# A change to a kernel

A Trainium2 kernel in Tile for eight cores. Each change is traced through the code before it is run; then its result is given, and at the end why.

## The inputs

From the reference program:

~~~python
D_MODEL = 1024
BATCH = 1
SEQ = 1024
DEPTH = 2
HEAD_DIM = 64
N_HEADS_A = D_MODEL // (2 * HEAD_DIM)
N_HEADS_B = D_MODEL // (2 * HEAD_DIM)
N_HEADS_C = D_MODEL // (2 * HEAD_DIM)
A_WIDTH = N_HEADS_A * HEAD_DIM
B_WIDTH = N_HEADS_B * HEAD_DIM
HYB_IN = 3 * A_WIDTH + 3 * B_WIDTH + N_HEADS_B
DIFF_QK = 2 * N_HEADS_C * HEAD_DIM
DIFF_V = N_HEADS_C * 2 * HEAD_DIM
D_FF = 2816
CONV_WIDTH = 3
ROPE_THETA = 10000.0
DILATED_PATTERNS = ((128, 1), (512, 4), (2048, 16))
BLOCK_Q = 128
NORM_EPS = 1e-6
SUBLN_EPS = 1e-5
N_EVEN = (DEPTH + 1) // 2
N_ODD = DEPTH // 2
kernel_name = "hybrid_dilated_fox_diffattn_convglu"
_drawn_inputs = setup_float32
def setup_float32(seed: int = 0) -> dict:
    key = jax.random.key(0)
    ks = jax.random.split(key, 20)
    nrm = lambda k, shape, fan_in: jax.random.normal(k, shape, jnp.float32) * fan_in ** -0.5
    return {
        "x": jax.random.normal(ks[0], (BATCH, SEQ, D_MODEL), jnp.float32),
        "attn_norm": 1.0 + 0.02 * jax.random.normal(ks[1], (DEPTH, D_MODEL), jnp.float32),
        "ffn_norm": 1.0 + 0.02 * jax.random.normal(ks[2], (DEPTH, D_MODEL), jnp.float32),
        "final_norm": 1.0 + 0.02 * jax.random.normal(ks[3], (D_MODEL,), jnp.float32),
        "hyb_w_in": nrm(ks[4], (N_EVEN, D_MODEL, HYB_IN), D_MODEL),
        "hyb_b_f": 2.0 + 0.5 * jax.random.normal(ks[5], (N_EVEN, N_HEADS_B), jnp.float32),
        "hyb_w_out": nrm(ks[6], (N_EVEN, A_WIDTH + B_WIDTH, D_MODEL), A_WIDTH + B_WIDTH),
        "diff_w_qkv": nrm(ks[7], (N_ODD, D_MODEL, 2 * DIFF_QK + DIFF_V), D_MODEL),
        "diff_lambda": 0.1 * jax.random.normal(ks[8], (N_ODD, 4, HEAD_DIM), jnp.float32),
        "diff_subln": 1.0 + 0.02 * jax.random.normal(ks[9], (N_ODD, 2 * HEAD_DIM), jnp.float32),
        "diff_w_out": nrm(ks[10], (N_ODD, DIFF_V, D_MODEL), DIFF_V),
        "ffn_w_up": nrm(ks[11], (DEPTH, D_MODEL, 2 * D_FF), D_MODEL),
        "ffn_conv_w": nrm(ks[12], (DEPTH, CONV_WIDTH, D_FF), CONV_WIDTH),
        "ffn_conv_b": 0.01 * jax.random.normal(ks[13], (DEPTH, D_FF), jnp.float32),
        "ffn_w_down": nrm(ks[14], (DEPTH, D_FF, D_MODEL), D_FF),
    }
def setup_float32(seed=0):
    import zlib
    import numpy as np
    out = dict(_drawn_inputs(seed))
    spreads = {}
    factors = {'final_norm': 9.043, 'diff_subln': 13.402, 'ffn_conv_b': 7.332}
    for name, (base, spread) in spreads.items():
        noise = np.random.default_rng([zlib.crc32(name.encode()), seed]).standard_normal(out[name].shape)
        drawn = base * np.exp(spread * noise) if base else spread * noise
        out[name] = __import__('jax').numpy.asarray(drawn.astype(out[name].dtype))
    for name, factor in factors.items():
        out[name] = (out[name] * factor).astype(out[name].dtype)
    return out
def setup_inputs():
    return {k: jnp.asarray(v).astype(jnp.bfloat16) for k, v in setup_float32(0).items()}
~~~

## The kernel

This version passes the check below.

~~~python
import math
import ml_dtypes
import numpy as np
from concourse import bass, mybir
AF = mybir.ActivationFunctionType
OP = mybir.AluOpType
AX = mybir.AxisListType
BF = mybir.dt.bfloat16
F32 = mybir.dt.float32
I32 = mybir.dt.int32
ds = bass.ds
P = 128
D = 1024
S = 1024
H = 512
FF = 2816
FC = 352
G8 = [list(range(8))]
NEG = -1e30
MT = (128, 128, 96)
def input_shard_spec():
    ax = ("core_a", "core_b", "hbm")
    return {
        "hyb_b_f": (None, ax),
        "ffn_conv_w": (None, None, ax),
        "ffn_conv_b": (None, ax),
    }
def _bf(a):
    return np.asarray(a, np.float32).astype(ml_dtypes.bfloat16)
def _consts():
    i = np.arange(P)
    ident = np.eye(P, dtype=np.float32)
    best = None
    for m in range(128, 256):
        a = m / 128.0
        v2 = float(_bf(math.log(2) / a))
        v3 = float(_bf(math.log(3) / a))
        e = max(abs(a * v2 - math.log(2)), abs(a * v3 - math.log(3)))
        if best is None or e < best[0]:
            best = (e, a, v2, v3)
    _, a, v2, v3 = best
    rot = np.zeros((P, P), np.float32)
    for b in (0, 64):
        for m in range(32):
            rot[b + m + 32, b + m] = -1.0
            rot[b + m, b + m + 32] = 1.0
    causq = np.where(i[None, :] <= i[:, None], 0.0, NEG)
    caust = np.where(i[None, :] >= i[:, None], 0.0, NEG)
    ones = np.ones((P, P), np.float32)
    def mult(delta, t2, t3):
        c = ((delta >= 0) & (delta <= 128)).astype(int)
        c = c + ((delta >= 0) & (delta <= 512) & (delta % 4 == 0))
        c = c + ((delta >= 0) & (delta % 16 == 0))
        return np.select([c == 0, c == 1, c == 2], [NEG, 0.0, t2], t3)
    x = np.arange(1024)
    mtab = mult(i[:, None] + 896 - x[None, :], a * v2, a * v3)
    lct = mult(x[None, :] - i[:, None], v2, v3)
    cb = np.concatenate([ident, a * ident, rot, causq, caust, ones, mtab, lct], axis=1)
    negu = np.where(i[:, None] <= i[None, :], -1.0, 0.0)
    cf = np.concatenate([negu, -ones], axis=1).astype(np.float32)
    inv = 1.0 / (10000.0 ** (np.arange(0, 64, 2, dtype=np.float32) / 64))
    ang = np.arange(S, dtype=np.float32)[:, None] * inv[None, :].astype(np.float32)
    ang = np.concatenate([ang, ang], axis=-1).T
    rope = np.concatenate([np.cos(ang), np.sin(ang)], axis=1)
    return _bf(cb), cf, _bf(rope)
def kernel(tc, ins, outs):
    nc = tc.nc
    V, A, T, SP, GP = nc.vector, nc.scalar, nc.tensor, nc.sync, nc.gpsimd
    out = outs[0]
    cbn, cfn, ropen = _consts()
    cb_d = nc.inline_tensor(cbn, name="cb_tab")
    cf_d = nc.inline_tensor(cfn, name="cf_tab")
    rope_d = nc.inline_tensor(ropen, name="rope_tab")
    pid = SP.partition_id()
    from contextlib import ExitStack
    with ExitStack() as ctx:
        cp = ctx.enter_context(tc.sbuf_pool(name="const", bufs=1))
        wp = ctx.enter_context(tc.sbuf_pool(name="weights", bufs=1))
        sp = ctx.enter_context(tc.sbuf_pool(name="work", bufs=2))
        pp = ctx.enter_context(tc.psum_pool(name="ps", bufs=8))
        def PS(dt=F32):
            return pp.tile([P, 512 if dt == F32 else 1024], dt, tag="ps", name="ps")
        def w2k(dt=F32, n=512, name="t2k"):
            return sp.tile([P, n], dt, tag="t2k", bufs=6, name=name)
        def small(shape, dt=F32, name="sm"):
            return sp.tile(shape, dt, tag="sm_" + name, bufs=3, name=name)
        def dep(later, earlier):
            tc.add_manual_dep(
                later.ins, earlier.ins.name,
                mybir.DependencyInfo(mybir.DependencyClass.Sync, mybir.DependencyReason.DATA),
                reason="pace load",
            )
        xt = []
        for hf in range(2):
            x_ = sp.tile([P, 4, D], BF, tag="nt", bufs=4, name="x")
            xt += [x_[:, t, :] for t in range(4)]
        for t in range(4):
            SP.dma_start(out=xt[t], in_=ins["x"][0, t * P:(t + 1) * P, :])
        cb = cp.tile([P, cbn.shape[1]], BF, name="cb")
        SP.dma_start(out=cb[:, 0:768], in_=cb_d[:, 0:768])
        ident, aident, rot = cb[:, 0:128], cb[:, 128:256], cb[:, 256:384]
        causq, caust, ones = cb[:, 384:512], cb[:, 512:640], cb[:, 640:768]
        mtab, lct = cb[:, 768:1792], cb[:, 1792:2816]
        W0 = wp.tile([P, 8, 385], BF, tag="wqkv", name="w0")
        w_in = ins["hyb_w_in"][0]
        for s_ in (0, 3, 1, 4, 2, 5):
            pos = (s_ % 3) * 2 + s_ // 3
            SP.dma_start(out=W0[:, :, pos * 64:pos * 64 + 64],
                         in_=w_in[:, ds(pid * 64 + s_ * 512, 64)].rearrange("(k p) c -> p k c", p=P))
        SP.dma_start(out=W0[:, :, 384:385], in_=w_in[:, ds(pid + 3072, 1)].rearrange("(k p) c -> p k c", p=P))
        vrow = cp.tile([64, P], BF, name="vrow")
        V.memset(vrow[:], 0.0)
        SP.dma_start(out=vrow[0:16, :], in_=ins["attn_norm"][:].rearrange("l (k c) -> (l k) c", c=P))
        SP.dma_start(out=vrow[16:32, :], in_=ins["ffn_norm"][:].rearrange("l (k c) -> (l k) c", c=P))
        for l in range(2):
            for t in range(3):
                r = 32 + l * 12 + t * 4
                SP.dma_start(out=vrow[r:r + 3, 0:MT[t]], in_=ins["ffn_conv_w"][l, :, t * P:t * P + MT[t]])
                SP.dma_start(out=vrow[r + 3:r + 4, 0:MT[t]], in_=ins["ffn_conv_b"][l:l + 1, t * P:t * P + MT[t]])
        SP.dma_start(out=vrow[56:57, :], in_=ins["diff_subln"][:, :])
        cf = cp.tile([P, 256], F32, name="cf")
        SP.dma_start(out=cf[:], in_=cf_d[:, :])
        cosT = [cp.tile([P, S], BF, tag="cos", name="cos0"), None]
        sinT = [cp.tile([P, S], BF, tag="sin", name="sin0"), None]
        GP.memset(cosT[0][64:128, :], 1.0)
        GP.memset(sinT[0][64:128, :], 0.0)
        SP.dma_start(out=cosT[0][0:64, :], in_=rope_d[:, 0:S])
        SP.dma_start(out=sinT[0][0:64, :], in_=rope_d[:, S:2 * S])
        for t in range(4, 8):
            SP.dma_start(out=xt[t], in_=ins["x"][0, t * P:(t + 1) * P, :])
        bfb = cp.tile([P, 1], BF, name="bfb")
        SP.dma_start(out=bfb[:], in_=ins["hyb_b_f"][:, :].to_broadcast([P, 1]))
        SP.dma_start(out=cb[:, 768:], in_=cb_d[:, 768:])
        xown = cp.tile([P, D], BF, name="xown")
        xh = ins["x"][0].rearrange("(h t) d -> h t d", h=2)
        for hf in range(2):
            SP.dma_start(out=xown[hf * 64:hf * 64 + 64, :], in_=ins["x"][0, ds(pid * 64 + hf * H, 64), :])
        vcol = cp.tile([P, 64], F32, name="vcol")
        pv = PS(BF)
        T.transpose(pv[:, 0:64], vrow[:, :], ident[0:64, 0:64])
        V.tensor_copy(vcol[:], pv[:, 0:64])
        cvh = cp.tile([P, 24], F32, name="cvh")
        V.tensor_scalar(cvh[:], vcol[:, 32:56], 0.5, None, OP.mult)
        def rsqrt(dst, src, scale, eps, n, post=1.0):
            ms = small([P, n], F32, f"rs_m{n}")
            y = small([P, n], F32, f"rs_y{n}")
            a = small([P, n], F32, f"rs_a{n}")
            V.tensor_scalar(ms[:], src, scale, eps, OP.mult, OP.add)
            V.tensor_scalar(y[:].bitcast(I32), ms[:].bitcast(I32), -0.5, 1597463007.0, OP.mult, OP.add)
            for it in range(3):
                last = it == 2
                V.tensor_tensor(a[:], y[:], y[:], OP.mult)
                V.scalar_tensor_tensor(a[:], a[:], -0.5, ms[:], OP.mult, OP.mult)
                if last and post != 1.0:
                    V.scalar_tensor_tensor(y[:], a[:], 1.5, y[:], OP.add, OP.mult)
                    V.tensor_scalar(dst, y[:], post, None, OP.mult)
                else:
                    V.scalar_tensor_tensor(dst if last else y[:], a[:], 1.5, y[:], OP.add, OP.mult)
        def fold(w, g0):
            for k in range(8):
                V.tensor_scalar(w(k), w(k), vcol[:, g0 + k:g0 + k + 1], None, OP.mult)
        Wo = [None, None]
        Wu = [None, None]
        Wd = [None, None]
        Wq1 = None
        def load_wo(l, after):
            w = wp.tile([P, 8, D], BF, tag="wo", name=f"wo{l}")
            Wo[l] = w
            for q in range(4):
                if l == 0:
                    for a in range(2):
                        i = SP.dma_start(
                            out=w[a * 64:a * 64 + 64, 2 * q:2 * q + 2, :],
                            in_=ins["hyb_w_out"][0, a * 512 + q * 128:a * 512 + q * 128 + 128, :].rearrange("(r p) c -> p r c", p=64))
                        if after is not None:
                            dep(i, after)
                else:
                    i = SP.dma_start(
                        out=w[:, 2 * q:2 * q + 2, :],
                        in_=ins["diff_w_out"][0, q * 256:q * 256 + 256, :].rearrange("(r p) c -> p r c", p=P))
                    if after is not None:
                        dep(i, after)
        def load_wu(l, after):
            w = wp.tile([P, 8, 2 * FC], BF, tag="wu", name=f"wu{l}")
            Wu[l] = w
            src = ins["ffn_w_up"][l].rearrange("(k p) f -> p k f", p=P)
            for q in range(2):
                for a in range(2):
                    i = SP.dma_start(out=w[:, 4 * q:4 * q + 4, a * FC:(a + 1) * FC],
                                     in_=src[:, 4 * q:4 * q + 4, ds(pid * FC + a * FF, FC)])
                    if after is not None:
                        dep(i, after)
            fold(lambda k: w[:, k, :], 16 + 8 * l)
        def load_wd(l, afters):
            pieces = []
            for r in range(8):
                w = wp.tile([P, 3, D], BF, tag=f"wd{r}", name=f"wd{l}_{r}")
                i = SP.dma_start(out=w[:, 0:2, :], in_=ins["ffn_w_down"][l, r * FC:r * FC + 256, :].rearrange("(t p) c -> p t c", p=P))
                j = SP.dma_start(out=w[0:96, 2, :], in_=ins["ffn_w_down"][l, r * FC + 256:r * FC + 352, :])
                if afters is not None:
                    dep(i, afters[r * len(afters) // 8])
                    dep(j, afters[r * len(afters) // 8])
                pieces.append(w)
            Wd[l] = pieces
        QK = [sp.tile([P, S], BF, tag=f"qk{i}", bufs=1, name=f"qk{i}") for i in range(4)]
        for i in range(4):
            GP.memset(QK[i][64:128, :], 0.0)
        for i in (2, 3):
            GP.memset(QK[i][64:66, :], 1.0)
        GP.memset(QK[1][96:98, :], 1.0)
        def proj_half(l, hf, mov, stat, wcol, vext, nv):
            c0 = hf * H
            marks = []
            for w in range(2):
                ps = PS()
                for k in range(8):
                    m = T.matmul(ps[:], lhsT=wcol(k, w), rhs=mov(k), start=(k == 0), stop=(k == 7))
                marks.append(m)
                qc = sp.tile([P, H], BF, tag="qc", bufs=2, name="qc")
                qs = sp.tile([P, H], BF, tag="qs", bufs=2, name="qs")
                V.tensor_tensor(qc[:], ps[:], cosT[l][:, c0:c0 + H], OP.mult)
                V.tensor_tensor(qs[:], ps[:], sinT[l][:, c0:c0 + H], OP.mult)
                p2 = PS()
                T.matmul(p2[:], lhsT=ident, rhs=qc[:], start=True, stop=False)
                T.matmul(p2[:], lhsT=rot, rhs=qs[:], start=False, stop=True)
                for u in range(2):
                    A.activation(QK[2 * w + u][0:64, c0:c0 + H], p2[64 * u:64 * u + 64, :], AF.Copy, scale=0.125 if w == 0 else 1.0)
            for tp in range(2):
                ps = PS()
                pv_ = ps[:].rearrange("p (u c) -> p u c", u=2)
                for u in range(2):
                    for k in range(8):
                        T.matmul(pv_[:, u, 0:vext], lhsT=stat(2 * tp + u, k), rhs=nv(k)[0][2], start=(k == 0), stop=(k == 7))
                yield 4 * hf + 2 * tp, pv_
        def s_pass(hf, u, kr, dil, nmst):
            q, kk = QK[u], QK[2 + u]
            npc = hf + 1
            mx = small([P, 4, 2], F32, "mx")
            for ii in range(4):
                i = 4 * hf + ii
                for pc in range(npc):
                    k0 = pc * H
                    n = min(H, (i + 1) * P - k0)
                    diag = (k0 + n == (i + 1) * P) and not dil
                    ps = PS()
                    T.matmul(ps[:, 0:n], lhsT=q[0:kr, i * P:(i + 1) * P], rhs=kk[0:kr, k0:k0 + n], start=True, stop=not diag)
                    if diag:
                        T.matmul(ps[:, n - P:n], lhsT=ident, rhs=causq, start=False, stop=True)
                    if dil:
                        dump = sp.tile([P, H], BF, tag="dump", bufs=1, name="dump")
                        o = k0 - P * i + 896
                        V.tensor_tensor_reduce(dump[:, 0:n], ps[:, 0:n], mtab[:, o:o + n], 1.0, -3e38, OP.add, OP.max, mx[:, ii, pc:pc + 1])
                    else:
                        V.reduce_max(mx[:, ii, pc:pc + 1], ps[:, 0:n], axis=AX.X)
            if npc == 2:
                V.tensor_tensor(mx[:, :, 0], mx[:, :, 0], mx[:, :, 1], OP.max)
            mst = small([P, 4, 2], BF, "mst")
            V.tensor_scalar(mst[:, :, 0], mx[:, :, 0], -1.0, None, OP.mult)
            V.scalar_tensor_tensor(mst[:, :, 1], mx[:, :, 0], -1.0, mst[:, :, 0], OP.mult, OP.subtract)
            ps = PS()
            for ii in range(4):
                T.matmul(ps[64:66, ii * P:(ii + 1) * P], lhsT=mst[:, ii, :], rhs=ident, start=True, stop=True)
            V.tensor_copy(q[64:66, hf * H:(hf + 1) * H], ps[64:66, :])
        def st_pass(hf, u, kr, dil):
            q, kk = QK[u], QK[2 + u]
            pts = []
            for j in range(4 * hf + 4):
                q0 = max(j * P, hf * H)
                n = (hf + 1) * H - q0
                ps = PS()
                diag = j >= 4 * hf
                T.matmul(ps[:, 0:n], lhsT=kk[0:kr, j * P:(j + 1) * P], rhs=q[0:kr, q0:q0 + n], start=True, stop=not (dil or diag))
                if dil:
                    T.matmul(ps[:, 0:n], lhsT=aident, rhs=lct[:, q0 - j * P:q0 - j * P + n], start=False, stop=True)
                elif diag:
                    T.matmul(ps[:, 0:P], lhsT=ident, rhs=caust, start=False, stop=True)
                pt = sp.tile([P, H], BF, tag="pt", bufs=10, name="pt")
                A.activation(pt[:, H - n:H], ps[:, 0:n], AF.Exp)
                pts.append(pt)
            return pts
        def pv(hf, pts, i, dst, vsl):
            ii = i - 4 * hf
            for j in range(i + 1):
                m = T.matmul(dst, lhsT=pts[j][:, ii * P:(ii + 1) * P], rhs=vsl(j), start=(j == 0), stop=(j == i))
            return m
        def transpose_out(osb, scale):
            pt_ = PS(BF)
            for ii in range(4):
                T.transpose(pt_[:, ii * P:(ii + 1) * P], osb[:, ii, :], ident)
            o = sp.tile([P, H], BF, tag="ot", bufs=2, name="ot")
            if scale is None:
                A.activation(o[:], pt_[:, 0:H], AF.Copy)
            else:
                A.activation(o[:], pt_[:, 0:H], AF.Copy, scale=scale)
            return o
        def bcast_send(dst, src, **pat):
            with tc.collective(replica_groups=G8, shared_outs=[dst], sems=1) as cc:
                (recv,) = cc.sems
                inc = cc.remote_dma_broadcast_einops(dst, src, remote_sem=recv, **pat)
                cc.wait_inc(recv, inc, acquire=[dst])
        hres = [[None, None] for _ in range(5)]
        def outproj(l, hf, oin):
            ps = PS()
            pv_ = ps[:].rearrange("p (c t) -> p c t", c=8)
            for c in range(8):
                for r in range(8):
                    m = T.matmul(pv_[:, c, :], lhsT=Wo[l][:, r, c * P:(c + 1) * P], rhs=oin[:, r, :], start=(r == 0), stop=(r == 7 and l == 1))
                if l == 0:
                    T.matmul(pv_[:, c, :], lhsT=xown[:, c * P:(c + 1) * P], rhs=ident[:, hf * 64:hf * 64 + 64], start=False, stop=True)
            return ps, m
        def down(l, hf, ain):
            ps = PS()
            pv_ = ps[:].rearrange("p (c t) -> p c t", c=8)
            for c in range(8):
                for r in range(8):
                    for t in range(3):
                        kk = MT[t]
                        m = T.matmul(pv_[:, c, :], lhsT=Wd[l][r][0:kk, t, c * P:(c + 1) * P], rhs=ain[0:kk, r, t, :], start=(r == 0 and t == 0), stop=(r == 7 and t == 2))
            return ps, m
        def finish_h(stage, hf, ps):
            h = sp.tile([P, H], F32, tag=f"h{hf}", bufs=2, name=f"h{hf}")
            if stage == 0:
                V.tensor_copy(h[:], ps[:])
            else:
                V.tensor_tensor(h[:], ps[:], hres[stage - 1][hf][:], OP.add)
            hres[stage][hf] = h
            sq = sp.tile([P, H], BF, tag="sq", bufs=2, name="sq")
            A.activation(sq[:], h[:], AF.Square)
            pss = PS()
            for c in range(8):
                T.matmul(pss[:, 0:64], lhsT=ones, rhs=sq[:, c * 64:(c + 1) * 64], start=(c == 0), stop=(c == 7))
            r = small([P, 64], F32, "rn")
            rsqrt(r[:], pss[:, 0:64], 1.0 / D, 1e-6, 64)
            n = sp.tile([P, H], BF, tag="nsend", bufs=2, name="nsend")
            V.tensor_tensor(n[:].rearrange("p (c t) -> p c t", c=8), h[:].rearrange("p (c t) -> p c t", c=8),
                            r[:].unsqueeze(1).to_broadcast([P, 8, 64]), OP.mult)
            return n
        def gather_n(n):
            nt = sp.tile([P, 8, H], BF, tag="nt", bufs=4, name="nt")
            bcast_send(nt[:].rearrange("p k (r t) -> p k r t", r=8), n[:].rearrange("p (k t) -> p k t", k=8), repeat="R p k t -> S p k R t")
            return nt
        def ffn_up(l, hf, nt, gbuf):
            asend = sp.tile([P, 8, 3, 64], BF, tag="asend", bufs=2, name="asend")
            GP.memset(asend[96:128, :, 2, :], 0.0)
            marks = []
            for t in range(3):
                M = MT[t]
                pg = PS()
                for k in range(8):
                    T.matmul(pg[0:M, :], lhsT=Wu[l][:, k, t * P:t * P + M], rhs=nt[:, k, :], start=(k == 0), stop=(k == 7))
                pu = PS()
                for k in range(8):
                    m = T.matmul(pu[0:M, :], lhsT=Wu[l][:, k, FC + t * P:FC + t * P + M], rhs=nt[:, k, :], start=(k == 0), stop=(k == 7))
                marks.append(m)
                o = 2 + hf * H
                cv = cvh[0:M, l * 12 + t * 4:l * 12 + t * 4 + 4]
                A.activation(gbuf[0:M, t, o:o + H], pg[0:M, :], AF.Copy)
                c0 = w2k(name="c0")
                A.activation(c0[0:M, :], pg[0:M, :], AF.Identity, bias=cv[:, 3:4], scale=cv[:, 2:3])
                c1 = w2k(name="c1")
                V.scalar_tensor_tensor(c1[0:M, :], gbuf[0:M, t, o - 1:o - 1 + H], cv[:, 1:2], c0[0:M, :], OP.mult, OP.add)
                c2 = w2k(name="c2")
                V.scalar_tensor_tensor(c2[0:M, :], gbuf[0:M, t, o - 2:o - 2 + H], cv[:, 0:1], c1[0:M, :], OP.mult, OP.add)
                th = w2k(name="th")
                A.activation(th[0:M, :], c2[0:M, :], AF.Tanh)
                u1 = w2k(name="u1")
                V.tensor_tensor(u1[0:M, :], c2[0:M, :], pu[0:M, :], OP.mult)
                V.scalar_tensor_tensor(asend[0:M, :, t, :], th[0:M, :].rearrange("p (s q) -> p s q", s=8), 1.0,
                                       u1[0:M, :].rearrange("p (s q) -> p s q", s=8), OP.add, OP.mult)
            arecv = sp.tile([P, 8, 3, 64], BF, tag="arecv", bufs=2, name="arecv")
            bcast_send(arecv[:].rearrange("p r t q -> p r (t q)"), asend[:].rearrange("p s t q -> p (s t q)"), rearrange="R p (S f) -> S p R f")
            return arecv, marks
        load_wo(0, None)
        load_wu(0, None)
        nt0 = []
        for hf in range(2):
            ss = small([P, 4], F32, "ss0")
            for tt in range(4):
                sqd = w2k(BF, 1024, "sqd")
                A.activation(sqd[:], xt[4 * hf + tt], AF.Square, accum_out=ss[:, tt:tt + 1])
            r0 = small([P, 4], F32, "r0")
            rsqrt(r0[:], ss[:], 1.0 / D, 1e-6, 4)
            n0 = sp.tile([P, 4, 8, P], BF, tag="nt", bufs=4, name="n0")
            for tt in range(4):
                xr = w2k(BF, 1024, "xr")
                V.tensor_scalar(xr[:], xt[4 * hf + tt], r0[:, tt:tt + 1], None, OP.mult)
                pt_ = PS(BF)
                for k in range(8):
                    T.transpose(pt_[:, k * P:(k + 1) * P], xr[:, k * P:(k + 1) * P], ident)
                if tt % 2 == 0:
                    A.activation(n0[:, tt].rearrange("p k c -> p (k c)"), pt_[:], AF.Copy)
                else:
                    V.tensor_copy(n0[:, tt].rearrange("p k c -> p (k c)"), pt_[:])
            nt0.append(n0)
        fold(lambda k: W0[:, k, :], 0)
        V0 = sp.tile([P, 8, 2, 65], BF, tag="v", bufs=1, name="v0")
        GP.memset(V0[:, :, :, 64:65], 1.0)
        F0 = cp.tile([P, 8], F32, name="f0")
        carry = cp.tile([P, 9], F32, name="carry")
        V.memset(carry[:, 0:1], 0.0)
        bff = cp.tile([P, 1], F32, name="bff")
        V.tensor_copy(bff[:], bfb[:])
        def qkv0(hf):
            n0 = nt0[hf]
            for tt, ps in proj_half(0, hf, lambda k: n0[:, :, k, :], lambda tt, k: n0[:, tt, k, :],
                                    lambda k, w: W0[:, k, P * w:P * w + P], 129,
                                    lambda k: [(0, 129, W0[:, k, 256:385])]):
                A.activation(V0[:, tt:tt + 2, :, 0:64], ps[:, :, 0:128].rearrange("p u (h c) -> p u h c", h=2), AF.Copy)
                V.tensor_scalar(F0[:, tt:tt + 2], ps[:, :, 128], bff[:, 0:1], None, OP.add)
            f = F0[:, 4 * hf:4 * hf + 4]
            mn = small([P, 4], F32, "mn")
            V.scalar_tensor_tensor(mn[:], f, -1.0, f, OP.mult, OP.min)
            e = small([P, 4], F32, "fe")
            A.activation(e[:], mn[:], AF.Exp)
            ll = small([P, 4], F32, "fl")
            A.activation(ll[:], e[:], AF.Ln, bias=1.0)
            lf = small([P, 4], F32, "lf")
            V.scalar_tensor_tensor(lf[:], f, 0.0, ll[:], OP.min, OP.subtract)
            for b in range(4):
                g = 4 * hf + b
                V.tensor_tensor(carry[:, g + 1:g + 2], carry[:, g:g + 1], lf[:, b:b + 1], OP.add)
            pc = PS()
            T.matmul(pc[:, 0:4], lhsT=cf[:, 0:128], rhs=lf[:], start=True, stop=False)
            T.matmul(pc[:, 0:4], lhsT=cf[:, 128:256], rhs=carry[:, 4 * hf:4 * hf + 4], start=False, stop=True)
            cst = small([P, 4, 2], BF, "cst")
            V.tensor_copy(cst[:, :, 0], pc[:, 0:4])
            V.tensor_tensor(cst[:, :, 1], pc[:, 0:4], cst[:, :, 0], OP.subtract)
            pr = PS()
            for b in range(4):
                T.matmul(pr[96:98, b * P:(b + 1) * P], lhsT=cst[:, b, :], rhs=ident, start=True, stop=True)
            V.tensor_copy(QK[3][96:98, hf * H:(hf + 1) * H], pr[96:98, :])
        def attn0(hf):
            s_pass(hf, 0, 64, True, None)
            s_pass(hf, 1, 98, False, None)
            osb = sp.tile([P, 4, P], BF, tag="osb", bufs=2, name="osb")
            for u in range(2):
                pts = st_pass(hf, u, 66 if u == 0 else 98, u == 0)
                po = PS()
                pv_ = po[:].rearrange("p (i c) -> p i c", i=4)
                for ii in range(4):
                    pv(hf, pts, 4 * hf + ii, pv_[:, ii, 0:65], lambda j: V0[:, j, u, :])
                rec = small([P, 4], F32, "rec")
                V.reciprocal(rec[:], pv_[:, :, 64])
                V.tensor_tensor(osb[:, :, 64 * u:64 * u + 64], pv_[:, :, 0:64], rec[:].unsqueeze(2).to_broadcast([P, 4, 64]), OP.mult)
            o = transpose_out(osb, None)
            oin = sp.tile([P, 8, 64], BF, tag="oin", bufs=2, name="oin")
            bcast_send(oin[:], o[:], rearrange="R p (S f) -> S p R f")
            return oin
        qkv0(0)
        qkv0(1)
        oinA = attn0(0)
        load_wd(0, None)
        oinB = attn0(1)
        psA, mA = outproj(0, 0, oinA)
        nA = gather_n(finish_h(0, 0, psA))
        psB, mB = outproj(0, 1, oinB)
        nB = gather_n(finish_h(0, 1, psB))
        Wq1 = wp.tile([P, 8, 3, P], BF, tag="wqkv", name="wq1")
        src = ins["diff_w_qkv"][0].rearrange("(k p) (s h c) -> p k s h c", p=P, s=3, h=8)
        for k in range(8):
            SP.dma_start(out=Wq1[:, k], in_=src[:, k, :, ds(pid, 1), :].rearrange("p s o c -> p s (o c)"))
        fold(lambda k: Wq1[:, k].rearrange("p s c -> p (s c)"), 8)
        load_wo(1, None)
        cosT[1] = cp.tile([P, S], BF, tag="cos", name="cos1")
        sinT[1] = cp.tile([P, S], BF, tag="sin", name="sin1")
        for i in range(2):
            SP.dma_start(out=cosT[1][64 * i:64 * i + 64, :], in_=rope_d[:, 0:S])
            SP.dma_start(out=sinT[1][64 * i:64 * i + 64, :], in_=rope_d[:, S:2 * S])
        lam_init = 0.8 - 0.6 * math.exp(-0.3)
        lpb = cp.tile([P, 256], BF, name="lpb")
        lam_src = ins["diff_lambda"][0:1].rearrange("o a b -> o (a b)")
        SP.dma_start(out=lpb[:], in_=lam_src.to_broadcast([P, 256]))
        lsum = cp.tile([P, 2], F32, name="lsum")
        ldump = cp.tile([P, 64], F32, name="ldump")
        for a in range(2):
            V.tensor_tensor_reduce(ldump[:], lpb[:, a * 128:a * 128 + 64], lpb[:, a * 128 + 64:a * 128 + 128], 1.0, 0.0, OP.mult, OP.add, lsum[:, a:a + 1])
        lexp = cp.tile([P, 2], F32, name="lexp")
        A.activation(lexp[:], lsum[:], AF.Exp)
        lam = cp.tile([P, 1], F32, name="lam")
        V.tensor_scalar(lam[:], lexp[:, 0:1], lexp[:, 1:2], lam_init, OP.subtract, OP.add)
        gb = sp.tile([P, 3, 2 + S], BF, tag="gbuf", bufs=1, name="gbuf")
        GP.memset(gb[:, :, 0:2], 0.0)
        aA, _ = ffn_up(0, 0, nA, gb)
        aB, _ = ffn_up(0, 1, nB, gb)
        psA, _ = down(0, 0, aA)
        nA = gather_n(finish_h(1, 0, psA))
        psB, _ = down(0, 1, aB)
        nB = gather_n(finish_h(1, 1, psB))
        load_wu(1, None)
        load_wd(1, None)
        V1 = sp.tile([P, 8, 129], BF, tag="v", bufs=1, name="v1")
        GP.memset(V1[:, :, 128:129], 1.0)
        def qkv1(hf, nt):
            for tt, ps in proj_half(1, hf, lambda k: nt[:, k, :], lambda tt, k: nt[:, k, tt * P:(tt + 1) * P],
                                    lambda k, w: Wq1[:, k, w, :], 128, lambda k: [(0, 128, Wq1[:, k, 2, :])]):
                A.activation(V1[:, tt:tt + 2, 0:128], ps[:, :, 0:128], AF.Copy)
        def attn1(hf):
            s_pass(hf, 0, 64, False, None)
            s_pass(hf, 1, 64, False, None)
            res = []
            for u in range(2):
                pts = st_pass(hf, u, 66, False)
                for ip in range(2):
                    po = PS()
                    pv_ = po[:].rearrange("p (i c) -> p i c", i=2)
                    for ii in range(2):
                        pv(hf, pts, 4 * hf + 2 * ip + ii, pv_[:, ii, 0:129], lambda j: V1[:, j, :])
                    res.append(pv_)
                if u == 0:
                    a1 = w2k(name="a1")
                    a1v = a1[:].rearrange("p (i c) -> p i c", i=4)
                    for ip in range(2):
                        rec = small([P, 2], F32, "rec1")
                        V.reciprocal(rec[:], res[ip][:, :, 128])
                        V.tensor_tensor(a1v[:, 2 * ip:2 * ip + 2, :], res[ip][:, :, 0:128], rec[:].unsqueeze(2).to_broadcast([P, 2, 128]), OP.mult)
            ssq = small([P, 4], F32, "ssq")
            for ip in range(2):
                rec = small([P, 2], F32, "rec2")
                V.reciprocal(rec[:], res[2 + ip][:, :, 128])
                V.tensor_scalar(rec[:], rec[:], lam[:, 0:1], -1.0, OP.mult, OP.mult)
                for ii in range(2):
                    q = 2 * ip + ii
                    V.scalar_tensor_tensor(a1v[:, q, :], res[2 + ip][:, ii, 0:128], rec[:, ii:ii + 1], a1v[:, q, :], OP.mult, OP.add)
                    dump = sp.tile([P, P], BF, tag="dump2", bufs=2, name="dump2")
                    V.tensor_tensor_reduce(dump[:], a1v[:, q, :], a1v[:, q, :], 1.0, 0.0, OP.mult, OP.add, ssq[:, q:q + 1])
            r = small([P, 4], F32, "rsub")
            rsqrt(r[:], ssq[:], 1.0 / 128, 1e-5, 4, post=1.0 - lam_init)
            osb = sp.tile([P, 4, P], BF, tag="osb", bufs=2, name="osb")
            V.tensor_tensor(osb[:], a1v, r[:].unsqueeze(2).to_broadcast([P, 4, 128]), OP.mult)
            o = transpose_out(osb, vcol[:, 56:57])
            oin = sp.tile([P, 8, 64], BF, tag="oin", bufs=2, name="oin")
            bcast_send(oin[:], o[:], rearrange="R p (S f) -> S p R f")
            return oin
        qkv1(0, nA)
        qkv1(1, nB)
        oinA = attn1(0)
        oinB = attn1(1)
        psA, _ = outproj(1, 0, oinA)
        nA = gather_n(finish_h(2, 0, psA))
        psB, _ = outproj(1, 1, oinB)
        nB = gather_n(finish_h(2, 1, psB))
        gb = sp.tile([P, 3, 2 + S], BF, tag="gbuf", bufs=1, name="gbuf")
        GP.memset(gb[:, :, 0:2], 0.0)
        aA, _ = ffn_up(1, 0, nA, gb)
        aB, _ = ffn_up(1, 1, nB, gb)
        fnb = cp.tile([64, D], BF, name="fnb")
        SP.dma_start(out=fnb[:], in_=ins["final_norm"][:].unsqueeze(0).to_broadcast([64, D]))
        for hf, ain in ((0, aA), (1, aB)):
            ps, _ = down(1, hf, ain)
            n = finish_h(3, hf, ps)
            pt_ = PS(BF)
            for c in range(8):
                T.transpose(pt_[0:64, c * P:(c + 1) * P], n[:, c * 64:(c + 1) * 64], ident)
            fo_ = w2k(BF, D, "fo")
            fo = fo_[0:64]
            V.tensor_tensor(fo, pt_[0:64, :], fnb[:], OP.mult)
            fin = wp.tile([P, 8, D], BF, tag="wo", name="fin")
            bcast_send(fin[0:64], fo, repeat="R p f -> S p R f")
            SP.dma_start(out=out[0, hf * H:(hf + 1) * H, :].rearrange("(r p) f -> p r f", p=64), in_=fin[0:64])
~~~

## The check

Each version is built for the chip and then run in the instruction-level simulator with its race detector on. The run must end, and the outputs must be finite and agree with the reference within bounds. A version can fail by a data race, a semaphore race, a deadlock, NaN or inf, wrong values, a read of memory that it has not written, or a refusal by the build. The simulator fills memory that was never written with NaN and refuses most reads of bytes that still belong to an earlier tile. Tile gives a tile its slot at its first write; tiles of one tag take their slots in the order in which the code first writes them, while other ready work may be reordered; a deadlock over slots is found when the kernel is built. The race detector takes semaphore waits and drains, with what follows from them, as order. Queue order serves between TensorE's matmuls and transposes, except in the row-tile case below; on another engine it does not order a compute instruction's write after an earlier compute instruction's read, whatever the distance. It also counts as data races, when nothing orders them, two engines on one PSUM bank and 32-partition quadrant, reads included; two matmuls from different row tiles of one tiling mode into one bank and quadrant; and two Pool instructions in which different Q7 cores both read or both write the same 16 partitions, the cores being counted from each operand's start partition. A wait on an engine's compute instruction covers its earlier compute instructions. Most reads of SBUF or PSUM bytes last written under another tensor's name are refused, padding included.

## Change 1, to the kernel above

~~~diff
--- before.py
+++ after.py
@@ -108,18 +108,10 @@
             SP.dma_start(out=W0[:, :, pos * 64:pos * 64 + 64],
                          in_=w_in[:, ds(pid * 64 + s_ * 512, 64)].rearrange("(k p) c -> p k c", p=P))
         SP.dma_start(out=W0[:, :, 384:385], in_=w_in[:, ds(pid + 3072, 1)].rearrange("(k p) c -> p k c", p=P))
-        vrow = cp.tile([64, P], BF, name="vrow")
+        vrow = cp.tile([32, P], BF, name="vrow")
         V.memset(vrow[:], 0.0)
-        SP.dma_start(out=vrow[0:16, :], in_=ins["attn_norm"][:].rearrange("l (k c) -> (l k) c", c=P))
-        SP.dma_start(out=vrow[16:32, :], in_=ins["ffn_norm"][:].rearrange("l (k c) -> (l k) c", c=P))
-        for l in range(2):
-            for t in range(3):
-                r = 32 + l * 12 + t * 4
-                SP.dma_start(out=vrow[r:r + 3, 0:MT[t]], in_=ins["ffn_conv_w"][l, :, t * P:t * P + MT[t]])
-                SP.dma_start(out=vrow[r + 3:r + 4, 0:MT[t]], in_=ins["ffn_conv_b"][l:l + 1, t * P:t * P + MT[t]])
-        SP.dma_start(out=vrow[56:57, :], in_=ins["diff_subln"][:, :])
-        cf = cp.tile([P, 256], F32, name="cf")
-        SP.dma_start(out=cf[:], in_=cf_d[:, :])
+        GP.dma_start(out=vrow[0:16, :], in_=ins["attn_norm"][:].rearrange("l (k c) -> (l k) c", c=P))
+        GP.dma_start(out=vrow[16:32, :], in_=ins["ffn_norm"][:].rearrange("l (k c) -> (l k) c", c=P))
         cosT = [cp.tile([P, S], BF, tag="cos", name="cos0"), None]
         sinT = [cp.tile([P, S], BF, tag="sin", name="sin0"), None]
         GP.memset(cosT[0][64:128, :], 1.0)
@@ -130,25 +122,28 @@
             SP.dma_start(out=xt[t], in_=ins["x"][0, t * P:(t + 1) * P, :])
         bfb = cp.tile([P, 1], BF, name="bfb")
         SP.dma_start(out=bfb[:], in_=ins["hyb_b_f"][:, :].to_broadcast([P, 1]))
+        cf = cp.tile([P, 256], F32, name="cf")
+        SP.dma_start(out=cf[:], in_=cf_d[:, :])
         SP.dma_start(out=cb[:, 768:], in_=cb_d[:, 768:])
         xown = cp.tile([P, D], BF, name="xown")
-        xh = ins["x"][0].rearrange("(h t) d -> h t d", h=2)
         for hf in range(2):
             SP.dma_start(out=xown[hf * 64:hf * 64 + 64, :], in_=ins["x"][0, ds(pid * 64 + hf * H, 64), :])
-        vcol = cp.tile([P, 64], F32, name="vcol")
-        pv = PS(BF)
-        T.transpose(pv[:, 0:64], vrow[:, :], ident[0:64, 0:64])
-        V.tensor_copy(vcol[:], pv[:, 0:64])
-        cvh = cp.tile([P, 24], F32, name="cvh")
-        V.tensor_scalar(cvh[:], vcol[:, 32:56], 0.5, None, OP.mult)
+        vrow2 = cp.tile([32, P], BF, name="vrow2")
+        V.memset(vrow2[:], 0.0)
+        for l in range(2):
+            for t in range(3):
+                r = l * 12 + t * 4
+                GP.dma_start(out=vrow2[r:r + 3, 0:MT[t]], in_=ins["ffn_conv_w"][l, :, t * P:t * P + MT[t]])
+                GP.dma_start(out=vrow2[r + 3:r + 4, 0:MT[t]], in_=ins["ffn_conv_b"][l:l + 1, t * P:t * P + MT[t]])
+        GP.dma_start(out=vrow2[24:25, :], in_=ins["diff_subln"][:, :])
         def rsqrt(dst, src, scale, eps, n, post=1.0):
             ms = small([P, n], F32, f"rs_m{n}")
             y = small([P, n], F32, f"rs_y{n}")
             a = small([P, n], F32, f"rs_a{n}")
             V.tensor_scalar(ms[:], src, scale, eps, OP.mult, OP.add)
             V.tensor_scalar(y[:].bitcast(I32), ms[:].bitcast(I32), -0.5, 1597463007.0, OP.mult, OP.add)
-            for it in range(3):
-                last = it == 2
+            for it in range(2):
+                last = it == 1
                 V.tensor_tensor(a[:], y[:], y[:], OP.mult)
                 V.scalar_tensor_tensor(a[:], a[:], -0.5, ms[:], OP.mult, OP.mult)
                 if last and post != 1.0:
@@ -203,11 +198,6 @@
                 pieces.append(w)
             Wd[l] = pieces
         QK = [sp.tile([P, S], BF, tag=f"qk{i}", bufs=1, name=f"qk{i}") for i in range(4)]
-        for i in range(4):
-            GP.memset(QK[i][64:128, :], 0.0)
-        for i in (2, 3):
-            GP.memset(QK[i][64:66, :], 1.0)
-        GP.memset(QK[1][96:98, :], 1.0)
         def proj_half(l, hf, mov, stat, wcol, vext, nv):
             c0 = hf * H
             marks = []
@@ -370,29 +360,29 @@
             arecv = sp.tile([P, 8, 3, 64], BF, tag="arecv", bufs=2, name="arecv")
             bcast_send(arecv[:].rearrange("p r t q -> p r (t q)"), asend[:].rearrange("p s t q -> p (s t q)"), rearrange="R p (S f) -> S p R f")
             return arecv, marks
-        load_wo(0, None)
-        load_wu(0, None)
         nt0 = []
-        for hf in range(2):
-            ss = small([P, 4], F32, "ss0")
+        def norm0(hf):
+            n0 = sp.tile([P, 4, 8, P], BF, tag="nt", bufs=4, name="n0")
+            nt0.append(n0)
             for tt in range(4):
+                x_ = xt[4 * hf + tt]
+                ss = small([P, 1], F32, "ss0")
                 sqd = w2k(BF, 1024, "sqd")
-                A.activation(sqd[:], xt[4 * hf + tt], AF.Square, accum_out=ss[:, tt:tt + 1])
-            r0 = small([P, 4], F32, "r0")
-            rsqrt(r0[:], ss[:], 1.0 / D, 1e-6, 4)
-            n0 = sp.tile([P, 4, 8, P], BF, tag="nt", bufs=4, name="n0")
-            for tt in range(4):
+                if tt % 2 == 0:
+                    A.activation(sqd[:], x_, AF.Square, accum_out=ss[:])
+                else:
+                    V.tensor_tensor_reduce(sqd[:], x_, x_, 1.0, 0.0, OP.mult, OP.add, ss[:])
+                r0 = small([P, 1], F32, "r0")
+                GP.tensor_scalar(r0[:], ss[:], D * 1e-6, -0.5, OP.add, OP.pow)
                 xr = w2k(BF, 1024, "xr")
-                V.tensor_scalar(xr[:], xt[4 * hf + tt], r0[:, tt:tt + 1], None, OP.mult)
+                V.tensor_scalar(xr[:], x_, r0[:], math.sqrt(D), OP.mult, OP.mult)
                 pt_ = PS(BF)
                 for k in range(8):
                     T.transpose(pt_[:, k * P:(k + 1) * P], xr[:, k * P:(k + 1) * P], ident)
                 if tt % 2 == 0:
+                    V.tensor_copy(n0[:, tt].rearrange("p k c -> p (k c)"), pt_[:])
+                else:
                     A.activation(n0[:, tt].rearrange("p k c -> p (k c)"), pt_[:], AF.Copy)
-                else:
-                    V.tensor_copy(n0[:, tt].rearrange("p k c -> p (k c)"), pt_[:])
-            nt0.append(n0)
-        fold(lambda k: W0[:, k, :], 0)
         V0 = sp.tile([P, 8, 2, 65], BF, tag="v", bufs=1, name="v0")
         GP.memset(V0[:, :, :, 64:65], 1.0)
         F0 = cp.tile([P, 8], F32, name="f0")
@@ -446,13 +436,33 @@
             oin = sp.tile([P, 8, 64], BF, tag="oin", bufs=2, name="oin")
             bcast_send(oin[:], o[:], rearrange="R p (S f) -> S p R f")
             return oin
+        norm0(0)
+        vcol = cp.tile([P, 32], F32, name="vcol")
+        pv = PS(BF)
+        T.transpose(pv[:, 0:32], vrow[0:32, :], ident[0:32, 0:32])
+        V.tensor_copy(vcol[:], pv[:, 0:32])
+        fold(lambda k: W0[:, k, :], 0)
+        for i in (1, 3):
+            GP.memset(QK[i][64:128, :], 0.0)
+        for i in (2, 3):
+            GP.memset(QK[i][64:66, :], 1.0)
+        GP.memset(QK[1][96:98, :], 1.0)
         qkv0(0)
+        norm0(1)
+        oinA = attn0(0)
         qkv0(1)
-        oinA = attn0(0)
+        load_wo(0, None)
+        load_wu(0, None)
         load_wd(0, None)
-        oinB = attn0(1)
+        vcol2 = cp.tile([P, 32], F32, name="vcol2")
+        pv2 = PS(BF)
+        T.transpose(pv2[:, 0:32], vrow2[:, :], ident[0:32, 0:32])
+        V.tensor_copy(vcol2[:], pv2[:, 0:32])
+        cvh = cp.tile([P, 24], F32, name="cvh")
+        V.tensor_scalar(cvh[:], vcol2[:, 0:24], 0.5, None, OP.mult)
         psA, mA = outproj(0, 0, oinA)
         nA = gather_n(finish_h(0, 0, psA))
+        oinB = attn0(1)
         psB, mB = outproj(0, 1, oinB)
         nB = gather_n(finish_h(0, 1, psB))
         Wq1 = wp.tile([P, 8, 3, P], BF, tag="wqkv", name="wq1")
@@ -527,16 +537,16 @@
             rsqrt(r[:], ssq[:], 1.0 / 128, 1e-5, 4, post=1.0 - lam_init)
             osb = sp.tile([P, 4, P], BF, tag="osb", bufs=2, name="osb")
             V.tensor_tensor(osb[:], a1v, r[:].unsqueeze(2).to_broadcast([P, 4, 128]), OP.mult)
-            o = transpose_out(osb, vcol[:, 56:57])
+            o = transpose_out(osb, vcol2[:, 24:25])
             oin = sp.tile([P, 8, 64], BF, tag="oin", bufs=2, name="oin")
             bcast_send(oin[:], o[:], rearrange="R p (S f) -> S p R f")
             return oin
         qkv1(0, nA)
+        oinA = attn1(0)
         qkv1(1, nB)
-        oinA = attn1(0)
-        oinB = attn1(1)
         psA, _ = outproj(1, 0, oinA)
         nA = gather_n(finish_h(2, 0, psA))
+        oinB = attn1(1)
         psB, _ = outproj(1, 1, oinB)
         nB = gather_n(finish_h(2, 1, psB))
         gb = sp.tile([P, 3, 2 + S], BF, tag="gbuf", bufs=1, name="gbuf")
~~~

### Trace

**Step 1. The hunks in order.**
- Hunk 1: `vrow` shrinks from 64 to 32 rows; its two norm loads move from `SP` to `GP`; the conv and subln rows leave; `cf` leaves this place.
- Hunk 2: `cf` is loaded later. `vcol`, the transpose through `pv = PS(BF)` and `cvh` leave this place. `vrow2` [32, P] arrives with 13 `GP` loads. `rsqrt` runs 2 trips instead of 3.
- Hunk 3: the `QK` memsets leave this place.
- Hunk 4: `load_wo(0)` and `load_wu(0)` leave; the input norm becomes `norm0(hf)`, with `GP.tensor_scalar(..., OP.add, OP.pow)` and [P, 1] tiles `ss0` and `r0`; the `W0` fold leaves.
- Hunk 5: the main sequence changes. `norm0(0)`, `vcol` [P, 32], `pv = PS(BF)`, the fold, fewer memsets, `qkv0(0)`, `norm0(1)`, `attn0(0)`, `qkv0(1)`, weight loads, `vcol2`, `cvh`, `outproj`, `attn0(1)`.
- Hunk 6: the subln column becomes `vcol2[:, 24:25]`; `attn1(0)` moves before `qkv1(1)`, and `attn1(1)` after the first gather.

**Step 2. `vrow`, `vrow2` and their columns.** `V.memset(vrow[:], 0.0)` covers 32 rows; the attn loads fill 0..15 and the ffn loads 16..31. After the transpose, column k is attn layer 0, 8+k attn layer 1, 16+8l+k ffn layer l. The folds use g0 = 0, 8, 16 and 24, so the last column read is 31, inside [P, 32]. For `vrow2`, r = l*12 + t*4: first trip l=0, t=0 gives rows 0..3; a middle one l=0, t=2 gives 8..11; the last l=1, t=2 gives 20..23. Row 24 is subln. `cvh` takes columns 0..23 and `ffn_up` indexes `l * 12 + t * 4`, which agrees. Rows 25..31 and the tails of the 96-wide pieces hold the memset zeros, so the transpose meets no unwritten byte.

**Step 3. `rsqrt` with two trips.** Does accuracy suffer? The bit-trick seed is off by about 3.4%; one Newton step leaves about 1.5·e² ≈ 0.17%, and the second about 5e-6. That is far below bf16 rounding. `last = it == 1` still picks the trip that writes `dst`, and the `post` branch is reached on it.

**Step 4. The new norm formula.** `r0 = (ss + D*1e-6)^-0.5`, then `xr = x * r0 * sqrt(D)`. This equals (ss/D + 1e-6)^-0.5 times x, as before. `ss` is written by `A` (accum_out) on even tt and by `V` on odd tt, each before the `GP` read in tile history. Both operands of the Pool instruction are SBUF tiles starting at partition 0, so the Pool engine touches no PSUM. Whether `OP.pow` is accepted on Pool the Trainium skill does not say; no printed line refuses it.

**Step 5. The `QK` memsets.** Which rows above 64 are read? For u=0, `st_pass` takes 66 rows of `QK[0]` and `QK[2]`. `QK[2][64:66]` is set to 1.0, and `QK[0][64:66]` is written by `s_pass` for the half's columns before `st_pass` reads them. For u=1, 98 rows of `QK[1]` and `QK[3]` are read; both are zeroed on 64:128, then `QK[3][64:66]` and `QK[1][96:98]` become 1.0, and `QK[3][96:98]` comes from `qkv0`. Dropping the zeroing of 0 and 2 leaves rows 66..127 of those unread: `s_pass(hf, 0, 64, ...)` reads 64 rows only.

**Step 6. The half-by-half order.** `attn0(0)` before `qkv0(1)`: for hf=0, `st_pass` runs j=0..3, so key columns 0..511, query columns 0..511 and `V0` tiles 0..3 are read, all written by `qkv0(0)`. `carry` columns 1..4 also come from half 0. `attn1(0)` is causal the same way, over `V1` tiles 0..3. Tag `nt` has 4 slots: two x tiles, n0 of half 0, n0 of half 1; the first gather then takes the first x slot, whose readers end in `norm0(0)`. No cycle appears there.

**Step 7. The name `pv`.** Who holds this name when it is used? In the old text `pv = PS(BF)` ran near the top, and `def pv(hf, pts, i, dst, vsl):` came after it in the same scope of `kernel`, so the function was the last binding. In the new text the assignment stands after `norm0(0)`:
`pv = PS(BF)`
`T.transpose(pv[:, 0:32], vrow[0:32, :], ident[0:32, 0:32])`
The diff leaves the `def pv` where it was, earlier than this. Both bind the same local variable of `kernel`, so from here `pv` is a PSUM tile.

**Step 8. Does a later line call it?** `attn0` has `pv(hf, pts, 4 * hf + ii, pv_[:, ii, 0:65], lambda j: V0[:, j, u, :])`. Inside `attn0` only `pv_` is assigned; `pv` is free, so Python looks it up in the enclosing `kernel` cell at call time. The sequence is `norm0(0)`, the rebinding, `qkv0(0)`, `norm0(1)`, `attn0(0)`. In `qkv0` the helper `proj_half` assigns only `pv_`, so nothing fails there. In `attn0(0)`, both `s_pass` calls and the first `st_pass` (u=0, 4 pts) trace; then at ii=0 the tile object is called with five arguments. Tiles are used here by indexing, and nothing printed makes one callable, so this raises a TypeError while the kernel is being traced.

**Step 9. Could anything restore the function?** `pv2 = PS(BF)` is a different name, and it comes after `attn0(0)`. No `def pv` or other assignment to `pv` follows the new one, and the call is not under a condition. `attn1` would meet the same object.

**Step 10. Remaining places.** `cf` is loaded before `qkv0` reads it. `load_wo(0)` fills `Wo[0]` before `outproj(0, 0)`, and `load_wd(0)` precedes `down(0, ...)`. `load_wu(0)` folds with `vcol`, already bound. Removing `xh` takes away an unused view. SBUF growth is a few hundred bytes per partition.

**Step 11. Weighing.** The arithmetic, columns, slots and first writes hold. The rebinding of `pv` is met on the only path through the Python code, before any scheduling or simulation, so no schedule avoids it. The forecast is that construction of the kernel stops at the first `pv(...)` call in `attn0(0)`, which counts as a refusal by the build.

Verdict before the run: the build refuses it (chance of passing: 3 in 100).

### Result

The version was refused by the build.

~~~text
AssertionError: tensor_scalar on nc.gpsimd: op0=add and op1=pow must each be one of bypass, add, subtract, mult, max, min, is_equal, is_gt, is_ge, is_le, is_lt, the Pool engine's TENSOR_SCALAR op set (neuron-cc: NCC_IXCG966 "Instruction engine check failed (Pool)"; a bit-vector op pair is a Vector-engine-only form there, NCC_IBIR766). not_equal and the bit-vector ops run on nc.vector.tensor_scalar; divide, pow, mod and abs_max on neither engine's tensor_scalar
~~~

## Trying a fix

The message refuses `GP.tensor_scalar(r0[:], ss[:], D * 1e-6, -0.5, OP.add, OP.pow)` in `norm0`: op0=add is in the Pool set, op1=pow is not, and pow is on neither engine's `tensor_scalar`, so moving the line to `V` would not help. `norm0(0)` meets this line first while the kernel is traced. A repair has to supply (ss + D*1e-6)^-0.5 from permitted operations. The helper `rsqrt` does so with scale 1.0, eps `D * 1e-6` and n 1, and the following factor `math.sqrt(D)` stays right. The refusal hides the fault of steps 7 to 9: `pv = PS(BF)` replaces the function `pv` before `attn0(0)` calls it. That tile needs another name; moving its transpose is unnecessary.

~~~diff
--- before.py
+++ after.py
@@ -374,5 +374,5 @@
                     V.tensor_tensor_reduce(sqd[:], x_, x_, 1.0, 0.0, OP.mult, OP.add, ss[:])
                 r0 = small([P, 1], F32, "r0")
-                GP.tensor_scalar(r0[:], ss[:], D * 1e-6, -0.5, OP.add, OP.pow)
+                rsqrt(r0[:], ss[:], 1.0, D * 1e-6, 1)
                 xr = w2k(BF, 1024, "xr")
                 V.tensor_scalar(xr[:], x_, r0[:], math.sqrt(D), OP.mult, OP.mult)
@@ -439,7 +439,7 @@
         norm0(0)
         vcol = cp.tile([P, 32], F32, name="vcol")
-        pv = PS(BF)
-        T.transpose(pv[:, 0:32], vrow[0:32, :], ident[0:32, 0:32])
-        V.tensor_copy(vcol[:], pv[:, 0:32])
+        pv1 = PS(BF)
+        T.transpose(pv1[:, 0:32], vrow[0:32, :], ident[0:32, 0:32])
+        V.tensor_copy(vcol[:], pv1[:, 0:32])
         fold(lambda k: W0[:, k, :], 0)
         for i in (1, 3):
~~~

No pow remains, and `pv` stays the function through every attention call. `rsqrt` with n 1 adds three small tags of [P, 1] in 3 slots each, a small SBUF cost, and only operation forms that the passing version already used. Two Newton steps leave an error near 5e-6. The `nt` order of x, x, n0, n0, then gathers has no cycle. The remaining risk is a fault in the reordered sequence that both refusals hid. Chance of passing: 86 in 100.

The patched version passed the check.

The run confirms that the build accepts both edits together, and the patched version was not run on a chip. The patch cures both faults without added order; neither edit was tested alone. It gives up the Pool share of the input norm: `rsqrt` issues eight `V` operations per tile in place of one on `GP`. The forecast's "both refusals" is false: one refusal was run, and that of `pv` was only foreseen.

## Why change 1 failed

The rule is the builder's own assertion: each op of a `tensor_scalar` issued on Pool must belong to that engine's fixed list. Before the change, the input norm took its inverse root through `rsqrt`, on `V`, with mult and add only. The name `pv` follows Python's rule that a nested function looks up a free name when it is called; the old assignment stood before the `def`, which protected the calls.

On a chip. The build refuses this version, so no program exists and nothing reaches a chip.

The trace in hindsight. Right outcome by a wrong cause: steps 7, 8 and 11 decided it on the name `pv`, but the build stopped earlier, in the first trip of `norm0(0)`. Step 4 held the real line and closed it with "no printed line refuses it"; the value was right, the op was not. Step 11's "The arithmetic, columns, slots and first writes hold" passes over that op, and its "stops at the first `pv(...)` call in `attn0(0)`" is false. Neither the rebinding of `pv`, which step 11 says "is met", nor the TypeError of step 8 is reached in this run.

The rebinding of `pv` is a real second fault by the code, though no run showed it by itself.

To carry over. When a change gives a `tensor_scalar` a new op or a new engine, check each of its two ops against the set that the engine accepts for that instruction. By the message, pow is accepted on neither Pool's nor Vector's `tensor_scalar`. Treat an op that is not confirmed as an open risk at the first place the build meets it.
